# A change to a kernel

A Trainium2 kernel in raw Bass. Each change is traced through the code before it is run; then its result is given, and at the end why.

## The inputs

From the reference program:

~~~python
D_MODEL = 1024
BATCH = 1
SEQ = 256
DEPTH = 1
EPS = 1e-6
GRID_W = 64
D_MIX = D_MODEL
GLA_HEADS = 4
GLA_DK = 64
GLA_DV = 128
GLA_KEY_WIDTH = GLA_HEADS * GLA_DK
GLA_WIDTH = GLA_HEADS * GLA_DV
GLA_GATE_RANK = 16
GLA_GATE_NORM = 16.0
GLA_CHUNK = 64
ATT_HEADS = 8
ATT_KV_HEADS = 2
ATT_HEAD_DIM = 64
ATT_WIDTH = ATT_HEADS * ATT_HEAD_DIM
ATT_KV_WIDTH = ATT_KV_HEADS * ATT_HEAD_DIM
Q_BLOCK = 128
ROPE_THETA = 10000.0
N_GROUPS = 8
EXPERTS_PER_GROUP = 8
N_EXPERTS = N_GROUPS * EXPERTS_PER_GROUP
TOP_K = 2
D_EXPERT = 512
MOE_BLOCK = 128
IN_SIZES = (GLA_KEY_WIDTH, GLA_KEY_WIDTH, GLA_WIDTH, GLA_WIDTH,
            GLA_GATE_RANK, GLA_GATE_RANK,
            ATT_WIDTH, ATT_KV_WIDTH, ATT_KV_WIDTH)
D_IN = 2336
N_MEM = 256
NORM_EPS = 1e-6
NEG_INF = -1e30
MIX_WIDTH = D_MODEL
MOBA_WIDTH = MIX_WIDTH // 2
RET_WIDTH = MIX_WIDTH - MOBA_WIDTH
MOBA_HEAD_DIM = 64
MOBA_HEADS = MOBA_WIDTH // MOBA_HEAD_DIM
MOBA_BLOCK = 256
MOBA_TOPK = 3
MOBA_Q_BLOCK = 32
def setup_inputs(seed=0):
    out = dict(first_inputs(seed))
    for name, value in second_inputs(seed + 1).items():
        if name != "x":
            out[name + "_2"] = value
    return out
def setup_inputs(seed=0):
    import zlib
    import numpy as np
    out = dict(_drawn_inputs(seed))
    spreads = {}
    factors = {'gla_up_fwd_bias': 2.936,
     'gla_out_gain': 3.78,
     'q_norm_gain': 2.859,
     'k_norm_gain': 2.768,
     'b_group': 4.863,
     'b_expert': 5.897,
     'att_out_gain': 4.025,
     'norm2_gain': 2.816}
    for name, (base, spread) in spreads.items():
        noise = np.random.default_rng([zlib.crc32(name.encode()), seed]).standard_normal(out[name].shape)
        drawn = base * np.exp(spread * noise) if base else spread * noise
        out[name] = __import__('jax').numpy.asarray(drawn.astype(out[name].dtype))
    for name, factor in factors.items():
        out[name] = (out[name] * factor).astype(out[name].dtype)
    return out
~~~

## The kernel

This version passes the check below. Parts that the changes do not touch are left out, as marked.

~~~python
from contextlib import ExitStack
import numpy as np
import concourse.bass as bass
from concourse import mybir
F32 = mybir.dt.float32
I32 = mybir.dt.int32
ALU = mybir.AluOpType
ACT = mybir.ActivationFunctionType
AX = mybir.AxisListType
P = 128
SEQ, D = 256, 1024
TT = SEQ // P
KD = D // P
EPS = 1e-6
GLA_H, GLA_DK, GLA_DV, GLA_CHUNK, GLA_RANK = 4, 64, 128, 64, 16
GATE_NORM = 16.0
GQA_H, GQA_KV, HD = 8, 2, 64
NG, EPG, NE, F_EXP = 8, 8, 64, 512
D_IN = 2336
# ... lines 20 to 26 stand in the diff
KF = D_FF // P
GU_COLS = 256
N_GU = D_FF // GU_COLS
RING, SLOT = 6, 4096
TOK = 32
BATCH = 4
NB = NE // BATCH
MAX_ROUNDS = SEQ // TOK
NEG = -1e30
# ... lines 36 to 38 left out
PRE_UNITS = 10
GQA_PAIRS = [(0, 2), (1, 3), (4, 6), (5, 7)]
MOE_UNITS = [(part, q) for q in range(BATCH) for part in ("gate", "up", "down")]
assert len(MOE_UNITS) == 2 * RING
def shape_constants():
# ... lines 44 to 47 left out
    half = GLA_CHUNK // 2
# ... lines 49 to 52 left out
    cols = {
# ... lines 54 to 63 left out
        "slot": np.tile(np.arange(TOK), (P, 1)),
# ... lines 65 to 74 left out
    at, n = {}, 0
    for name, a in cols.items():
        at[name] = (n, n + a.shape[1])
        n += a.shape[1]
    c1 = np.concatenate([np.asarray(a, f) for a in cols.values()], 1)
    causal = np.where(t <= s, 0.0, NEG)
# ... lines 81 to 101 left out
def build(nc, t_in, consts, out):
    c1_at, c2_at = consts["c1_at"], consts["c2_at"]
    with ExitStack() as ctx:
# ... lines 105 to 128 left out
        def S(name):
            name = counted.get(name, (name,))[0]
            if name not in sems:
                sems[name] = ctx.enter_context(nc.semaphore(name))
            return sems[name]
        def at(name, value):
            _, base, stride = counted.get(name, (name, 0, 1))
            return S(name), base + stride * value
        ring = sb("ring", RING * SLOT)
        x = sb("x", TT * D).rearrange("p (t d) -> p t d", t=TT)
        xn = sb("xn", TT * D).rearrange("p (t d) -> p t d", t=TT)
        xT_ = sb("xT", KD * SEQ)
        xT = xT_.rearrange("p (k s) -> p k s", k=KD)
        mix_ = sb("mix", TT * D)
        mix = mix_.rearrange("p (t d) -> p t d", t=TT)
        big = sb("big", 6144)
        aux = sb("aux", 7680)
# ... lines 146 to 151 left out
        stat = sb("stat", 128)
# ... lines 153 to 156 left out
        def C2(name, lo=0, hi=None):
            a, b = c2_at[name]
            return c2[:, a + lo:(b if hi is None else a + hi)]
        ident = C1("ident")
        bank = [ctx.enter_context(nc.psum_tensor(f"bank{i}", [P, 512], F32)) for i in range(8)]
# ... lines 162 to 164 left out
        def slot(g):
            return ring[:, (g % RING) * SLOT:(g % RING + 1) * SLOT]
# ... lines 167 to 195 left out
        negmax = stat[:, 64:80]
        esum = stat[:, 80:96]
        ersum = stat[:, 96:112]
# ... lines 199 to 222 left out
        proj2 = big[:, :].rearrange("p (t c) -> p t c", t=TT)
        xn_flat = xn[:, :, :].rearrange("p t d -> p (t d)")
        c_kT = aux[:, 4096:6144].rearrange("p (k s) -> p k s", k=KD)
        c_v = aux[:, 0:2048].rearrange("p (t d) -> p t d", t=TT)
# ... lines 227 to 241 stand in the diff
        y = mix
        c_qT = big[:, 0:2048].rearrange("p (k s) -> p k s", k=KD)
        ffT = big[:, 0:KF * SEQ].rearrange("p (k s) -> p k s", k=KF)
        ff_e = xn_flat[:, 0:1024].rearrange("p (i c) -> p i c", i=4)
# ... lines 246 to 252 left out
        G2 = PRE_UNITS + len(MOE_UNITS)
        post = []
# ... lines 255 to 266 left out
        for u in range(N_GU):
            w = t_in["w_gate_up_2"][0]
            post.append(((chunks(w)[:, :, GU_COLS * u:GU_COLS * (u + 1)],
                          chunks(w)[:, :, D_FF + GU_COLS * u:D_FF + GU_COLS * (u + 1)]),
                         lambda s: s.rearrange("p (k w c) -> p k w c", k=KD, w=2), "gu_mm", 2 * u + 2))
        FF_PARTS = [(0, 8), (8, 16), (16, 22)]
        for half in range(2):
# ... lines 274 to 282 stand in the diff
            for t in range(TT):
                sp.dma_start(x[:, t, :], x_rows[:, t, :]).then_inc(S(f"x_in{t}"), 16)
            for g, (c, n) in enumerate(IN_UNITS):
                src = chunks(t_in["w_in"][0])[:, :, c:c + n]
                dst = slot(g)[:, 0:KD * n].rearrange("p (k c) -> p k c", k=KD)
                if g == 0:
                    sp.dma_start(dst[:, 0:4, :], src[:, 0:4, :]).then_inc(S("w1_first"), 16)
                    sp.dma_start(dst[:, 4:8, :], src[:, 4:8, :]).then_inc(S("w1_in0"), 16)
                else:
                    sp.dma_start(dst, src).then_inc(S(f"w1_in{g}"), 16)
            for g in range(RING, PRE_UNITS):
                sp.wait_ge(*at(*slot_read[g - RING]))
                w, u = (t_in["w_out"], OUT_G.index(g)) if g in OUT_G else (t_in["w_ckv_2"], CK_G.index(g))
                sp.dma_start(slot(g).rearrange("p (k c) -> p k c", k=KD), chunks(w[0])[:, :, 512 * u:512 * (u + 1)]
                             ).then_inc(S(f"w1_in{g % RING}"), 16)
            def moe_load(u, expert):
                part, _ = MOE_UNITS[u]
                w = t_in["w_" + part][0, expert].rearrange("e (p k) c -> p (e k c)", p=P)
                sp.dma_start(slot(PRE_UNITS + u), w).then_inc(S(f"moe_in{u % RING}"), 16)
            def moe_slot_free(u, done):
                part, q = MOE_UNITS[u - RING]
                n = done + q + 1 if u >= RING else done - BATCH + q + 1
                sp.wait_ge(*at("moe_d" if part == "down" else "moe_gu", n))
            def experts_of(b, u):
                return bass.ds(b * BATCH + MOE_UNITS[u][1], 1)
            for u in range(RING):
                if PRE_UNITS + u - RING == SCRATCH:
                    sp.wait_ge(*at("gla_o", TT))
                    sp.wait_ge(*at("gqa_pv", len(GQA_PAIRS) * TT))
                    sp.wait_ge(*at("mix_n", TT))
                else:
                    sp.wait_ge(*at(*slot_read[PRE_UNITS + u - RING]))
                moe_load(u, bass.ds(MOE_UNITS[u][1], 1))
            with sp.Fori(0, NB - 1) as b:
# ... lines 317 to 319 left out
                for u in range(RING):
                    moe_slot_free(u, b * BATCH + BATCH)
                    moe_load(u, experts_of(b + 1, u))
            for u in range(RING, 2 * RING):
                moe_slot_free(u, (NB - 1) * BATCH)
                moe_load(u, experts_of(NB - 1, u))
            sp.wait_ge(*at("rounds_ready", 1))
            rounds = sp.value_load(rounds_i[0:1, 0:1], min_val=1, max_val=MAX_ROUNDS)
            with sp.If(rounds > 1):
                with sp.Fori(1, rounds) as c, sp.Fori(0, NB) as b:
                    for u in range(2 * RING):
# ... lines 331 to 349 stand in the diff
            sp.wait_ge(*at("stored", 16 * TT))
        @block.gpsimd
        def _(pool):
            def load(dst, src, name):
                pool.dma_start(dst, src).then_inc(S(name), 16)
# ... lines 355 to 358 left out
            W = GLA_H * GLA_DK
            load(gate_up[0:16, 0:W], t_in["gla_up_fwd"][0], "gateup_in")
# ... lines 361 to 371 left out
            def rstd(name, n, width, col, ready):
                pool.wait_ge(*at(f"{name}_ss", ready))
                pool.tensor_scalar(stat[:, col:col + n], stat[:, col:col + n], 1.0 / width, EPS, ALU.mult,
                                   ALU.add).then_inc(S("pool_chain"), 1)
# ... lines 376 to 410 left out
                rstd_tile("pm", t, 38)
# ... lines 412 to 418 left out
                rstd_tile("pc", t, 50)
# ... lines 420 to 427 left out
        def _(pe):
            def transposes(name, src, t, b0=None):
                if b0 is None:
                    pe.wait_ge(*at(f"{name}_n", t + 1))
                    b0 = 4 + 2 * t
                for k in range(KD):
                    i = pe.transpose(bank[b0 + k // 4][:, (k % 4) * P:(k % 4 + 1) * P],
                                     src[:, t, k * P:(k + 1) * P], ident)
                i.then_inc(S(f"{name}_tp"), 1)
            def wait_T(name, t):
                pe.wait_ge(*at(f"{name}_Ta", t + 1))
                pe.wait_ge(*at(f"{name}_Tv", t + 1))
            def product(name, lhsT, u, t, w, n=512):
                for k in range(KD):
                    i = pe.matmul(bank[(2 * u + t) % 4][:, 0:n], lhsT[:, k, t * P:(t + 1) * P], w[:, k, :],
                                  start=(k == 0), stop=(k == KD - 1))
                i.then_inc(S(f"{name}_mm"), 1)
            def linear(name, T, lhsT, u, w, n=512):
                for t in range(TT):
                    if u == 0:
                        wait_T(T, t)
                    if u >= 2:
# ... lines 450 to 456 stand in the diff
                        for k in range(KD):
                            i = pe.matmul(bank[j0 + jj][:, m * SEQ + lo:m * SEQ + hi],
                                          w[:, k, (2 * jj + m) * P:(2 * jj + m + 1) * P], rhsT[:, k, lo:hi],
                                          start=(k == 0), stop=(k == KD - 1))
                    if hi == SEQ:
                        i.then_inc(S(f"{name}_mm"), 1)
            def attention(pe, name, units, qk, v_of, dv, pr, prT, key_tiles, score_banks, lag, before_third=None):
                NSB, NPR = len(score_banks), pr.shape[1]
                heads = units // TT
                order = [(t, h) for t in range(TT) for h in range(heads)]
# ... lines 467 to 754 left out
            with pe.Fori(0, rounds) as c, pe.Fori(0, NB) as b:
                it = c * NB + b
                def arrive(part, q):
                    u = MOE_UNITS.index((part, q))
                    pe.wait_ge(*at(f"moe_in{u % RING}", it * 32 + 16 * (u // RING + 1)))
# ... lines 760 to 770 left out
                def down(q):
# ... lines 772 to 796 left out
                for q in range(BATCH):
                    hidden_pair(q)
                    down(q)
# ... lines 800 to 802 left out
                for half in range(2):
                    for t in range(TT):
                        n = 2 * half + t
                        if n >= 2:
                            pe.wait_ge(*at("moe_xadd", it * 4 + n))
                        pe.matmul(bank[2 + n % 2][:, :], sel_gateT[:, t * P:(t + 1) * P],
# ... lines 809 to 815 stand in the diff
            def out_linear(name, T, g, next_T):
                for t in range(TT):
                    wait_T(T, t)
                    for u in range(2):
                        if t == 0:
                            post_wait(pe, g + u)
                        if (t, u) == (1, 1):
                            transposes(next_T, xn, 0)
                        product(name, xT, u, t, unit_of(g + u))
            def emptied(name, n):
                for t in range(TT):
                    pe.wait_ge(*at(f"{name}_ev{t}", n))
            pe.wait_ge(*at("moe_x", 1))
            for u in range(2):
                post_linear("cv", "mm", memT, u, u)
# ... lines 831 to 886 stand in the diff
            attention(pe, "cross", 8, lambda h, t: [(c_qT[:, 2 * h + m, t * P:(t + 1) * P], c_kT[:, 2 * h + m, :])
                                                    for m in range(2)],
                      lambda h, t, k: c_v[:, k, h * CROSS_D:(h + 1) * CROSS_D], CROSS_D, probs2, probsT2,
                      lambda t: TT, (2, 3), 1)
            for t in range(TT):
                transposes("cmix", mix, t)
# ... lines 893 to 899 stand in the diff
                                      w[:, k, gu, (j % 2) * P:(j % 2 + 1) * P],
                                      xT[:, k, lo:hi], start=(k == 0), stop=(k == KD - 1))
                if hi == SEQ:
                    i.then_inc(S("gu_mm"), 1)
            wait_T("pf", 0)
            for j in range(4):
                if j % 2 == 0:
                    post_wait(pe, 14 + j // 2)
                hidden(j, 0, P)
                if j == 1:
                    transposes("pf", xn, 1)
            wait_T("pf", 1)
            for j in range(4):
                hidden(j, P, SEQ)
            for j in range(4, KF):
                if j % 2 == 0:
# ... lines 916 to 930 stand in the diff
                    i.then_inc(S("down_mm"), 1)
        @block.scalar
        def _(act):
            A = nc.scalar.activation
            act_chain = [0]
            def link(i):
                i.then_inc(S("act_chain"), 1)
                act_chain[0] += 1
                act.wait_ge(*at("act_chain", act_chain[0]))
            def squares(name, src, col, junk, ready):
# ... lines 941 to 946 left out
            def evac_T(name, gain=None, dst=xT, tiles=range(TT), b0=(4, 6)):
                for t in tiles:
                    act.wait_ge(*at(f"{name}_tp", t + 1))
                    src = bank[b0[t]]
                    if gain is None:
                        i = A(dst[:, 0:4, t * P:(t + 1) * P], src[:, :].rearrange("p (k s) -> p k s", k=4), ACT.Copy)
                    else:
                        for k in range(4):
                            i = A(dst[:, k, t * P:(t + 1) * P], src[:, k * P:(k + 1) * P], ACT.Copy,
                                  scale=col_gain[:, gain, k:k + 1])
                    i.then_inc(S(f"{name}_Ta"), 1)
            def softmax(name, units, pr, key_tiles, score_banks, tile0_out=None):
                heads, NSB, NPR = units // TT, len(score_banks), pr.shape[1]
                for n in range(units):
                    act.wait_ge(*at(f"{name}_nm", n + 1))
                    if n >= NPR:
                        act.wait_ge(*at(f"{name}_ptp", n - NPR + 1))
                    if n == heads + 5 and tile0_out:
                        tile0_out()
                    w = key_tiles(n // heads) * P
                    src = bank[score_banks[n % NSB]][:, 0:w] if name != "moba" else pr[:, n % NPR, 0:w]
                    A(pr[:, n % NPR, 0:w], src, ACT.Exp, bias=negmax[:, n:n + 1],
                      accum_out=esum[:, n:n + 1]).then_inc(S(f"{name}_exp"), 1)
# ... lines 970 to 974 left out
            squares("n1", x, 0, mix, lambda t: act.wait_ge(*at(f"x_in{t}", 16)))
# ... lines 976 to 979 left out
            def in_evac(u):
                c, n = IN_UNITS[u]
                act.wait_ge(*at("in_mm", 2 * u + 1))
                A(proj[:, 0, c:c + n], bank[0][:, 0:n], ACT.Copy, scale=stat[:, 0:1]).then_inc(S("in_ev0"), 1)
# ... lines 984 to 1001 left out
            for i4 in range(4):
# ... lines 1003 to 1005 left out
                A(key_exp[:, i4, :, :], b.rearrange("p (t w c) -> p t w c", t=TT, w=2)[:, :, 0, :], ACT.Exp,
                  scale=-1.0 / GATE_NORM).then_inc(S("sum_exp"), 1)
# ... lines 1008 to 1018 left out
            def gqa_exp(n):
# ... lines 1020 to 1022 left out
                for j, h in enumerate(GQA_PAIRS[n % 4]):
                    c = 8 * (n // 4) + h
                    i = A(probs[:, n % 2, j * SEQ:(j + 1) * SEQ], bank[2 + n % 2][:, j * SEQ:(j + 1) * SEQ], ACT.Exp,
                          bias=negmax[:, c:c + 1], accum_out=esum[:, c:c + 1])
                i.then_inc(S("gqa_exp"), 1)
            def gla_copies(t):
                act.wait_ge(*at("gla_o", t + 1))
                for odd in range(2):
                    src = bank[6 + odd][:, 0:2 * P].rearrange("p (r d) -> p r d", r=2)
                    for dst, f, name in ((o_gla[:, t, :], ACT.Copy, "gla_oc"), (gate_tmp[:, 1, t, :], ACT.Square, "gla_sq")):
                        A(dst.rearrange("p (r o d) -> p r o d", r=2, o=2)[:, :, odd, :], src, f).then_inc(S(name), 1)
# ... lines 1034 to 1047 left out
            for t in range(TT):
                act.wait_ge(*at(f"in_ev{t}", 5))
                A(gla_sg[:, t, :], proj[:, t, C_GG:C_GG + 512], ACT.Silu).then_inc(S("gg_silu"), 1)
# ... lines 1051 to 1057 left out
            for t in range(TT):
# ... lines 1059 to 1062 left out
                A(xn[:, t, :].rearrange("p (k q) -> p q k", k=KD), x[:, t, :].rearrange("p (q k) -> p q k", k=KD), ACT.Copy,
                  scale=stat[:, 4 + t:5 + t]).then_inc(S("n2_n"), 1)
            act.wait_ge(*at("route_d", 1))
            A(rg[1], rg[0], ACT.Exp).then_inc(S("route_e"), 1)
            act.wait_ge(*at("route_d", 2))
            A(rs[6], rs[5], ACT.Exp).then_inc(S("route_e"), 1)
# ... lines 1069 to 1073 left out
            with act.Fori(0, rounds) as c, act.Fori(0, NB) as b:
                it = c * NB + b
                act.wait_ge(*at("moe_selT_tp", it + 1))
                A(sel_gateT, bank[5][:, 0:SEQ], ACT.Copy).then_inc(S("moe_selT"), 1)
# ... lines 1078 to 1081 left out
                for q in range(BATCH):
                    act.wait_ge(*at("moe_gu", it * BATCH + q + 1))
                    A(eg[:, q % 2, :], bank[q % 2][:, 0:P], ACT.Silu).then_inc(S("moe_e"), 1)
                    act.wait_ge(*at("moe_d", it * BATCH + q + 1))
                    for m in range(2):
                        i = A(y_batch[TOK * q:TOK * (q + 1), SEQ * m:SEQ * (m + 1)],
                              bank[6 + q % 2][TOK * m:TOK * (m + 1), 0:SEQ], ACT.Copy)
                    i.then_inc(S("moe_y_a"), 1)
            squares("fin", x, 6, mix, lambda t: act.wait_ge(*at("moe_x", 1)))
            def evac_even(name, n, dst_of, bank_of, scale=1.0):
                for u in range(n):
                    act.wait_ge(*at(f"{name}_mm", 2 * u + 1))
                    A(dst_of(u), bank_of(u), ACT.Copy, scale=scale).then_inc(S(f"{name}_ev0"), 1)
            def two_chunks(dst, j):
                return dst[:, 2 * j:2 * j + 2, :].rearrange("p k s -> p (k s)")
# ... lines 1097 to 1126 stand in the diff
            def y_square(name, of, col, t):
                act.wait_ge(*at(f"{name}_ev{t}", 2))
                square(of, y, col, xn, t)
            def y_and_next(name, of, col, nx, next_col, gain):
                y_half(name, 0)
                for t in range(TT):
                    y_square(name, of, col, t)
                    act.wait_ge(*at(f"{of}_x", t + 1))
                    square(nx, x, next_col, mix, t)
# ... lines 1136 to 1141 left out
            for j in range(KF):
# ... lines 1143 to 1145 left out
                A(ff_e[:, j % 4, :], bank[j % 4][:, 0:SEQ], ACT.Silu).then_inc(S("ff_silu"), 1)
# ... lines 1147 to 1150 left out
        def _(dve):
            V = nc.vector
            dve_chain = [0]
            def link(i):
                i.then_inc(S("dve_chain"), 1)
                dve_chain[0] += 1
                dve.wait_ge(*at("dve_chain", dve_chain[0]))
# ... lines 1158 to 1166 left out
            def evac_T(name, gain=None, dst=xT, tiles=range(TT), b0=(4, 6)):
                for t in tiles:
                    dve.wait_ge(*at(f"{name}_tp", t + 1))
                    src = bank[b0[t] + 1]
# ... lines 1171 to 1176 left out
            def attend(name, units, prT, key_tiles, maximum, lag, output):
                heads = units // TT
                for n in range(units + lag):
                    if n < units:
                        dve.wait_ge(*at(f"{name}_sc", n + 1))
                        maximum(n)
                    if n == heads + lag + 1:
                        output(0)
                    if n >= lag:
                        m = n - lag
                        dve.wait_ge(*at(f"{name}_ptp", m + 1))
                        if m >= 2:
                            dve.wait_ge(*at(f"{name}_pv", m - 1))
                        w = key_tiles(m // heads) * P
                        V.tensor_copy(prT[:, m % 2, 0:w], bank[6 + m % 2][:, 0:w]).then_inc(S(f"{name}_PT"), 1)
                output(1)
            def plain_max(name, score_banks):
                return lambda n: V.tensor_reduce(negmax[:, n:n + 1], bank[score_banks[n % len(score_banks)]][:, 0:SEQ], AX.X, ALU.max,
                                                 negate=True).then_inc(S(f"{name}_nm"), 1)
# ... lines 1196 to 1403 left out
            link(V.tensor_scalar(rounds_f[0:1, 0:7], C1("rounds")[0:1, :], rs[3][0:1, 0:1], 1.0, ALU.is_lt, ALU.add,
                                 accum_out=rounds_f[0:1, 7:8]))
            V.tensor_copy(rounds_i[0:1, 0:1], rounds_f[0:1, 7:8]).then_inc(S("rounds_ready"), 1)
            link(V.tensor_copy(slots_now, C1("slot")))
# ... lines 1408 to 1414 left out
            with dve.Fori(0, rounds) as c:
                with dve.Fori(0, NB) as b:
# ... lines 1417 to 1435 left out
                    V.tensor_tensor(xg[:, 4:8, :], bank[3][:, :].rearrange("p (k s) -> p k s", k=4),
                                    moe_gain[:, 4:8].unsqueeze(2).to_broadcast([P, 4, P]), ALU.mult).then_inc(S("moe_xg_v"), 1)
# ... lines 1438 to 1451 left out
                    for n in range(4):
                        half, t = n // 2, n % 2
                        xs = x[:, t, half * 512:(half + 1) * 512]
                        dve.wait_ge(*at("moe_cmb", it * 4 + n + 1))
                        V.tensor_tensor(xs, xs, bank[2 + n % 2][:, :], ALU.add).then_inc(S("moe_xadd"), 1)
                    assert links[0] == LINKS
                V.tensor_scalar(slots_now, slots_now, float(TOK), None, ALU.add).then_inc(S("moe_round"), 1)
                dve.wait_ge(*at("moe_round", c + 1))
            dve.wait_ge(*at("moe_xadd", rounds * (4 * NB) + 1))
            V.memset(stat[:, 121:122], 0.0).then_inc(S("moe_x"), 1)
            dve.wait_ge(*at("finalgain_in", 16))
            scaled("fin", x, 6, row_gain[:, 1, :], x, "x_final")
            def evac_odd(name, n, dst_of, bank_of, scale=None):
                for u in range(n):
                    dve.wait_ge(*at(f"{name}_mm", 2 * u + 2))
                    if scale is None:
                        i = V.tensor_copy(dst_of(u), bank_of(u))
                    else:
                        i = V.tensor_scalar(dst_of(u), bank_of(u), scale, None, ALU.mult)
                    i.then_inc(S(f"{name}_ev1"), 1)
            def two_chunks(dst, j):
                return dst[:, 2 * j:2 * j + 2, :].rearrange("p k s -> p (k s)")
            scaled("pm", x, 38)
            evac_odd("cv", 2, lambda u: c_v[:, 1, 512 * u:512 * (u + 1)], lambda u: bank[(2 * u + 1) % 4][:, :])
# ... lines 1476 to 1543 stand in the diff
                link(V.scalar_tensor_tensor(y[:, t, :], y[:, t, :], stat[:, col + t:col + t + 1], row_gain[:, row, :],
                                            ALU.mult, ALU.mult))
                V.tensor_tensor(x[:, t, :], x[:, t, :], y[:, t, :], ALU.add).then_inc(S(signal), 1)
# ... lines 1547 to 1599 left out
~~~

## The check

Each version is built for the chip and then run in the instruction-level simulator with its race detector on. The run must end, and the outputs must be finite and agree with the reference within bounds. A version can fail by a data race, a semaphore race, a deadlock, NaN or inf, wrong values, a read of memory that it has not written, or a refusal by the build. The simulator fills memory that was never written with NaN and refuses most reads of bytes that still belong to an earlier tile.

## Change 1, to the kernel above

~~~diff
--- before.py
+++ after.py
@@ -20,7 +20,11 @@
 C_GQ, C_GK, C_GV, C_GG, C_Z, C_AQ, C_AK, C_AV = 0, 256, 512, 1024, 1536, 1568, 2080, 2208
 D_IN2 = 3072
 C_MQ, C_MK, C_MV, C_RQ, C_RK, C_RV, C_RG = 0, 512, 1024, 1536, 1792, 2048, 2560
-IN2_UNITS = [C_MQ, C_MK, C_RQ, C_MV, C_RV, C_RG]
+IN2_UNITS = [C_MQ, C_MK, C_MV, C_RQ, C_RV, C_RG]
+MOBA_GROUPS = [(0, (0, 2, 4, 6)), (0, (1, 3, 5, 7)), (1, (0, 2)), (1, (4, 6)), (1, (1, 3)), (1, (5, 7))]
+POST_SLOTS = (4, 5, 0, 1, 2)
+POST_SCRATCH = 3
+POST_RING = len(POST_SLOTS)
 MOBA_H, RET_H, RET_DK, RET_DV = 8, 4, 64, 128
 CROSS_H, CROSS_D = 4, 256
 D_FF = 2816
@@ -227,15 +231,17 @@
         mem = row_gain
         mem_junk = aux[:, 1024:3072].rearrange("p (t d) -> p t d", t=TT)
         memT = c2[:, :].rearrange("p (k s) -> p k s", k=KD)
-        m_qT = xT_[:, 0:1024].rearrange("p (r s) -> p r s", r=4)
-        m_kT = xT_[:, 1024:2048].rearrange("p (r s) -> p r s", r=4)
+        post_scratch = slot(POST_SCRATCH)
+        m_qT = post_scratch[:, 0:1024].rearrange("p (r s) -> p r s", r=4)
+        m_kT = post_scratch[:, 1024:2048].rearrange("p (r s) -> p r s", r=4)
+        m_probs = post_scratch[:, 2048:3072].rearrange("p (i c) -> p i c", i=2)
+        m_probsT = post_scratch[:, 3072:3584]
         r_qT = aux[:, 2048:2560].rearrange("p (r s) -> p r s", r=2)
         r_kT = aux[:, 2560:3072].rearrange("p (r s) -> p r s", r=2)
         probs2 = aux[:, 3072:3584].rearrange("p (i c) -> p i c", i=2)
-        m_probs = aux[:, 6912:7680].rearrange("p (i c) -> p i c", i=3)
         probsT2 = aux[:, 3584:4096].rearrange("p (i c) -> p i c", i=2)
         r_scores = aux[:, 6144:7680].rearrange("p (h c) -> p h c", h=RET_H)
-        r_square = aux[:, 6144:7168].rearrange("p (t c) -> p t c", t=TT)
+        r_square = post_scratch[:, 2048:3072].rearrange("p (t c) -> p t c", t=TT)
         rope_tmp = xn_flat.rearrange("p (n t c) -> p n t c", n=4, t=TT)
         ret_o = xn_flat[:, 0:1024].rearrange("p (t c) -> p t c", t=TT)
         ret_g = xn_flat[:, 1024:2048].rearrange("p (t c) -> p t c", t=TT)
@@ -274,9 +280,11 @@
             for n, (k0, k1) in enumerate(FF_PARTS):
                 post.append((chunks(t_in["w_down_2"][0])[:, k0:k1, 512 * half:512 * half + 512],
                              lambda s, m=k1 - k0: s[:, 0:512 * m].rearrange("p (k c) -> p k c", k=m),
-                             "down_mm", 2 * TT))
+                             "down_mm", TT * (half + 1)))
+        def post_slot(u):
+            return slot(POST_SLOTS[u % POST_RING])
         def post_wait(eng, u):
-            eng.wait_ge(*at(f"w2_in{u % RING}", 32 * (u // RING + 1)))
+            eng.wait_ge(*at(f"w2_in{u % POST_RING}", 32 * (u // POST_RING + 1)))
         block = ctx.enter_context(nc.Block())
         @block.sync
         def _(sp):
@@ -331,19 +339,19 @@
                         moe_slot_free(u, c * NE + b * BATCH)
                         moe_load(u, experts_of(b, u))
             for u, (src, view, signal, value) in enumerate(post):
-                if u < RING:
-                    part, q = MOE_UNITS[u + RING]
+                if u < POST_RING:
+                    part, q = MOE_UNITS[RING + (POST_SLOTS[u] - G2) % RING]
                     sp.wait_ge(S("moe_d" if part == "down" else "moe_gu"), rounds * NE + (q + 2 - BATCH))
                 else:
-                    sp.wait_ge(*at(post[u - RING][2], post[u - RING][3]))
-                dst = view(slot(G2 + u))
+                    sp.wait_ge(*at(post[u - POST_RING][2], post[u - POST_RING][3]))
+                dst = view(post_slot(u))
                 if isinstance(src, tuple):
                     for w in range(2):
-                        sp.dma_start(dst[:, :, w, :], src[w]).then_inc(S(f"w2_in{u % RING}"), 16)
+                        sp.dma_start(dst[:, :, w, :], src[w]).then_inc(S(f"w2_in{u % POST_RING}"), 16)
                 else:
                     h = src.shape[1] // 2
-                    sp.dma_start(dst[:, 0:h, :], src[:, 0:h, :]).then_inc(S(f"w2_in{u % RING}"), 16)
-                    sp.dma_start(dst[:, h:, :], src[:, h:, :]).then_inc(S(f"w2_in{u % RING}"), 16)
+                    sp.dma_start(dst[:, 0:h, :], src[:, 0:h, :]).then_inc(S(f"w2_in{u % POST_RING}"), 16)
+                    sp.dma_start(dst[:, h:, :], src[:, h:, :]).then_inc(S(f"w2_in{u % POST_RING}"), 16)
             for t in range(TT):
                 sp.wait_ge(*at("ffn_x", t + 1))
                 sp.dma_start(out_rows[:, t, :], x[:, t, :]).then_inc(S("stored"), 16)
@@ -450,7 +458,7 @@
                         pe.wait_ge(*at(f"{name}_ev{t}", u - 1))
                     product(name, lhsT, u, t, w, n)
             def linear_T(name, g, rhsT, j0=0, tiles=slice(0, SEQ)):
-                w = slot(g).rearrange("p (k c) -> p k c", k=KD)
+                w = post_slot(g).rearrange("p (k c) -> p k c", k=KD)
                 lo, hi = tiles.start, tiles.stop
                 for jj in range(2):
                     for m in range(2):
@@ -809,7 +817,7 @@
                                   y_batch[:, half * 512:(half + 1) * 512], start=True, stop=True
                                   ).then_inc(S("moe_cmb"), 1)
             def unit_of(g):
-                return slot(G2 + g).rearrange("p (k c) -> p k c", k=KD)
+                return post_slot(g).rearrange("p (k c) -> p k c", k=KD)
             def post_linear(name, T, lhsT, u, g):
                 post_wait(pe, g)
                 linear(name, T, lhsT, u, unit_of(g))
@@ -831,56 +839,127 @@
             for t in range(TT):
                 transposes("pm", xn, t)
             emptied("cv", 2)
-            for u in range(6):
-                if u == 5:
-                    emptied("in2", 5)
-                    pe.wait_ge(*at("rope", 1))
-                    for w, c0 in enumerate((C_MQ, C_MK)):
-                        for r in range(4):
-                            for t in range(TT):
-                                i = pe.transpose(bank[4 + 2 * w + r // 2][:, (r % 2) * SEQ + t * P:(r % 2) * SEQ + (t + 1) * P],
-                                                 proj2[:, t, c0 + r * P:c0 + (r + 1) * P], ident)
-                            if r % 2 == 1:
-                                i.then_inc(S("m_tp"), 1)
+            def in2_products():
+                for u in range(6):
+                    post_wait(pe, 2 + u)
+                    w = unit_of(2 + u)
+                    for t in range(TT):
+                        if u == 0:
+                            wait_T("pm", t)
+                        else:
+                            pe.wait_ge(*at(f"in2_ev{t}", u))
+                        for k in range(KD):
+                            i = pe.matmul(bank[t][:, :], xT[:, k, t * P:(t + 1) * P], w[:, k, :], start=(k == 0),
+                                          stop=(k == KD - 1))
+                            if k == KD - 1:
+                                i.then_inc(S("in2_mm"), 1)
+                            yield
+            in2_steps = in2_products()
+            def project2(n):
+                for _ in range(n):
+                    next(in2_steps)
+            project2(38)
+            pe.wait_ge(*at("rope", 1))
+            for w, c0 in enumerate((C_MQ, C_MK)):
+                for r in range(4):
+                    for t in range(TT):
+                        i = pe.transpose(bank[2 + 2 * w + r // 2][:, (r % 2) * SEQ + t * P:(r % 2) * SEQ + (t + 1) * P],
+                                         proj2[:, t, c0 + r * P:c0 + (r + 1) * P], ident)
+                    if r % 2 == 1:
+                        i.then_inc(S("m_tp"), 1)
+            project2(6)
+            def moba_scores(n):
+                if n >= 2:
+                    pe.wait_ge(*at("moba_nm", n - 1))
+                t, heads = MOBA_GROUPS[n]
+                w = (t + 1) * P
+                for j, h in enumerate(heads):
+                    o = 64 * (h % 2)
+                    i = pe.matmul(bank[2 + n % 2][:, j * w:(j + 1) * w], m_qT[o:o + 64, h // 2, t * P:(t + 1) * P],
+                                  m_kT[o:o + 64, h // 2, 0:w], start=True, stop=True)
+                i.then_inc(S("moba_sc"), 1)
+            def moba_turn(n):
+                pe.wait_ge(*at("moba_exp", n + 1))
+                if n >= 1:
+                    pe.wait_ge(*at("moba_PT", n))
+                for c in range(4):
+                    i = pe.transpose(bank[4][:, c * P:(c + 1) * P], m_probs[:, n % 2, c * P:(c + 1) * P], ident)
+                i.then_inc(S("moba_ptp"), 1)
+            def moba_values(n):
+                pe.wait_ge(*at("moba_PT", n + 1))
+                if n == 0:
+                    for t in range(TT):
+                        pe.wait_ge(*at(f"in2_ev{t}", 3))
+                if n == 2:
+                    pe.wait_ge(*at("moba_o", 1))
+                t, heads = MOBA_GROUPS[n]
+                for j, h in enumerate(heads):
+                    for k in range(t + 1):
+                        i = pe.matmul(bank[5][:, h * HD:(h + 1) * HD], m_probsT[:, ((t + 1) * j + k) * P:((t + 1) * j + k + 1) * P],
+                                      proj2[:, k, C_MV + h * HD:C_MV + (h + 1) * HD], start=(k == 0), stop=(k == t))
+                i.then_inc(S("moba_pv"), 1)
+            def ret_scores(h):
+                r, o = h // 2, 64 * (h % 2)
+                if h == 0:
+                    pe.wait_ge(*at("r_T", 2))
+                if h >= 2:
+                    pe.wait_ge(*at("ret_decayed", h - 1))
+                b = bank[6 + h % 2]
+                pe.matmul(b[:, 0:SEQ], r_kT[o:o + 64, r, 0:P], r_qT[o:o + 64, r, :], start=True, stop=True)
+                pe.matmul(b[:, SEQ:SEQ + P], r_kT[o:o + 64, r, P:SEQ], r_qT[o:o + 64, r, P:SEQ], start=True,
+                          stop=True).then_inc(S("ret_sc"), 1)
+            pe.wait_ge(*at("m_T", 4))
+            for n in range(8):
+                if n < 6:
+                    moba_scores(n)
+                if n >= 2:
+                    moba_values(n - 2)
+                if 1 <= n < 7:
+                    moba_turn(n - 1)
+                project2(5)
+                if n == 5:
                     pe.wait_ge(*at("rope", 2))
                     for w, c0 in enumerate((C_RQ, C_RK)):
                         for r in range(2):
                             for t in range(TT):
-                                i = pe.transpose(bank[w][:, r * SEQ + t * P:r * SEQ + (t + 1) * P],
+                                i = pe.transpose(bank[6 + w][:, r * SEQ + t * P:r * SEQ + (t + 1) * P],
                                                  proj2[:, t, c0 + r * P:c0 + (r + 1) * P], ident)
                         i.then_inc(S("r_tp"), 1)
-                post_linear("in2", "pm", xT, u, 2 + u)
-            emptied("in2", 6)
-            pe.wait_ge(*at("r_T", 2))
-            for h in range(RET_H):
-                r, o = h // 2, 64 * (h % 2)
-                pe.matmul(bank[h][:, 0:SEQ], r_kT[o:o + 64, r, 0:P], r_qT[o:o + 64, r, :], start=True, stop=True)
-                pe.matmul(bank[h][:, SEQ:SEQ + P], r_kT[o:o + 64, r, P:SEQ], r_qT[o:o + 64, r, P:SEQ], start=True,
-                          stop=True).then_inc(S("ret_sc"), 1)
+                if n >= 6:
+                    ret_scores(2 * (n - 6))
+                    ret_scores(2 * (n - 6) + 1)
+            project2(4)
             pe.wait_ge(*at("ret_decayed", RET_H))
+            for t in range(TT):
+                pe.wait_ge(*at(f"in2_ev{t}", 5))
             for t in range(TT):
                 for h in range(RET_H):
                     for k in range(t + 1):
                         c = t * P if k == 0 else SEQ
-                        i = pe.matmul(bank[t][:, h * P:(h + 1) * P], r_scores[:, h, c:c + P],
+                        i = pe.matmul(bank[6 + t][:, h * P:(h + 1) * P], r_scores[:, h, c:c + P],
                                       proj2[:, k, C_RV + h * P:C_RV + (h + 1) * P], start=(k == 0), stop=(k == t))
                 i.then_inc(S("ret_o"), 1)
-            pe.wait_ge(*at("m_T", 4))
-            attention(pe, "moba", 16, lambda h, t: (m_qT[64 * (h % 2):64 * (h % 2) + 64, h // 2, t * P:(t + 1) * P],
-                                                    m_kT[64 * (h % 2):64 * (h % 2) + 64, h // 2, :]),
-                      lambda h, t, k: proj2[:, k, C_MV + h * HD:C_MV + (h + 1) * HD], HD, m_probs, probsT2,
-                      lambda t: t + 1, (2, 3, 0, 1), 2, lambda: pe.wait_ge(*at("ret_oc", TT)))
-            pe.wait_ge(*at("mix2_n", TT))
-            for t in range(TT):
-                transposes("mix2", mix, t)
-            out_linear("out2", "mix2", 8, "pc")
+            project2(6)
+            transposes("mix2", mix, 0)
+            project2(2)
+            emptied("in2", 6)
+            for t in range(TT):
+                wait_T("mix2", t)
+                for u in range(2):
+                    if t == 0:
+                        post_wait(pe, 8 + u)
+                    if (t, u) == (0, 1):
+                        transposes("mix2", mix, 1)
+                    if (t, u) == (1, 1):
+                        transposes("pc", xn, 0)
+                    product("out2", xT, u, t, unit_of(8 + u))
             emptied("out2", 2)
             for t in range(TT):
                 wait_T("pc", t)
                 for u in range(2):
                     if t == 0:
                         post_wait(pe, 10 + u)
-                    linear_T("cq", G2 + 10 + u, xT, 2 * u, slice(t * P, (t + 1) * P))
+                    linear_T("cq", 10 + u, xT, 2 * u, slice(t * P, (t + 1) * P))
                     if (t, u) == (0, 0):
                         transposes("pc", xn, 1)
             emptied("cq", 2)
@@ -893,7 +972,7 @@
             out_linear("co", "cmix", 12, "pf")
             emptied("co", 2)
             def hidden(j, lo, hi):
-                w = slot(G2 + 14 + j // 2).rearrange("p (k w c) -> p k w c", k=KD, w=2)
+                w = post_slot(14 + j // 2).rearrange("p (k w c) -> p k w c", k=KD, w=2)
                 for gu in range(2):
                     for k in range(KD):
                         i = pe.matmul(bank[j % 4][:, gu * SEQ + lo:gu * SEQ + hi],
@@ -916,15 +995,15 @@
                     post_wait(pe, 14 + j // 2)
                 pe.wait_ge(*at("ff_h", j - 3))
                 hidden(j, 0, SEQ)
-            for t in range(TT):
-                for half in range(2):
+            for half in range(2):
+                for t in range(TT):
                     for n, (k0, k1) in enumerate(FF_PARTS):
                         g = 14 + N_GU + 3 * half + n
                         if t == 0:
                             post_wait(pe, g)
                         if (t, half) == (0, 0):
                             pe.wait_ge(*at("ff_h", k1))
-                        w = slot(G2 + g)[:, 0:512 * (k1 - k0)].rearrange("p (k c) -> p k c", k=k1 - k0)
+                        w = post_slot(g)[:, 0:512 * (k1 - k0)].rearrange("p (k c) -> p k c", k=k1 - k0)
                         for k in range(k0, k1):
                             i = pe.matmul(bank[4 + 2 * half + t][:, :], ffT[:, k, t * P:(t + 1) * P], w[:, k - k0, :],
                                           start=(k == 0), stop=(k == KF - 1))
@@ -1097,30 +1176,45 @@
             squares("pm", x, 38, mix, lambda t: act.wait_ge(*at("x_final", t + 1)))
             evac_even("cv", 2, lambda u: c_v[:, 0, 512 * u:512 * (u + 1)], lambda u: bank[(2 * u) % 4][:, :])
             evac_T("pm", 1)
-            evac_even("in2", 5, lambda u: proj2[:, 0, IN2_UNITS[u]:IN2_UNITS[u] + 512], lambda u: bank[(2 * u) % 4][:, :])
-            act.wait_ge(*at("r_tp", 1))
-            A(two_chunks(r_qT, 0), bank[0][:, :], ACT.Copy).then_inc(S("r_T"), 1)
-            act.wait_ge(*at("in2_mm", 11))
-            A(proj2[:, 0, IN2_UNITS[5]:IN2_UNITS[5] + 512], bank[2][:, :], ACT.Copy).then_inc(S("in2_ev0"), 1)
+            def in2_evac(u):
+                act.wait_ge(*at("in2_mm", 2 * u + 1))
+                A(proj2[:, 0, IN2_UNITS[u]:IN2_UNITS[u] + 512], bank[0][:, :], ACT.Copy).then_inc(S("in2_ev0"), 1)
+            def moba_exp(n):
+                act.wait_ge(*at("moba_nm", n + 1))
+                t, heads = MOBA_GROUPS[n]
+                w = (t + 1) * P
+                for j, h in enumerate(heads):
+                    c = MOBA_H * t + h
+                    p = m_probs[:, n % 2, j * w:(j + 1) * w]
+                    i = A(p, p, ACT.Exp, bias=negmax[:, c:c + 1], accum_out=esum[:, c:c + 1])
+                i.then_inc(S("moba_exp"), 1)
+            in2_evac(0)
+            in2_evac(1)
             for r in range(2):
                 act.wait_ge(*at("m_tp", r + 1))
-                if r == 0:
-                    act.wait_ge(*at("in2_mm", 12))
-                A(two_chunks(m_qT, r), bank[4 + r][:, :], ACT.Copy, scale=HD ** -0.5).then_inc(S("m_T"), 1)
+                A(two_chunks(m_qT, r), bank[2 + r][:, :], ACT.Copy, scale=HD ** -0.5).then_inc(S("m_T"), 1)
+            in2_evac(2)
+            moba_exp(0)
+            moba_exp(1)
+            in2_evac(3)
+            for n in range(2, 6):
+                moba_exp(n)
+            in2_evac(4)
+            act.wait_ge(*at("r_tp", 1))
+            A(two_chunks(r_qT, 0), bank[6][:, :], ACT.Copy).then_inc(S("r_T"), 1)
+            in2_evac(5)
+            for t in range(TT):
+                act.wait_ge(*at("ret_o", t + 1))
+                A(r_square[:, t, :], bank[6 + t][:, :], ACT.Square).then_inc(S("ret_sq"), 1)
+                A(ret_o[:, t, :], bank[6 + t][:, :], ACT.Copy).then_inc(S("ret_oc"), 1)
             act.wait_ge(*at("rope", 2))
-            act.wait_ge(*at("in2_ev0", 6))
-            act.wait_ge(*at("in2_ev1", 6))
-            A(ret_g, proj2[:, :, C_RG:C_RG + 512], ACT.Silu).then_inc(S("rg_silu"), 1)
-            act.wait_ge(*at("ret_o", TT))
-            for t in range(TT):
-                A(r_square[:, t, :], bank[t][:, :], ACT.Square).then_inc(S("ret_sq"), 1)
-            for t in range(TT):
-                A(ret_o[:, t, :], bank[t][:, :], ACT.Copy).then_inc(S("ret_oc"), 1)
-            softmax("moba", 16, m_probs, lambda t: t + 1, (2, 3, 0, 1))
+            for t in range(TT):
+                act.wait_ge(*at(f"in2_ev{t}", 6))
+                A(ret_g[:, t, :], proj2[:, t, C_RG:C_RG + 512], ACT.Silu).then_inc(S("rg_silu"), 1)
             evac_T("mix2")
             def y_half(name, t):
                 for u in range(2):
-                    act.wait_ge(*at(f"{name}_mm", 2 * t + u + 1))
+                    act.wait_ge(*at(f"{name}_mm", 2 * u + t + 1 if name == "down" else 2 * t + u + 1))
                     A(y[:, t, 512 * u:512 * (u + 1)], bank_y(name, u, t)[:, :], ACT.Copy).then_inc(S(f"{name}_ev{t}"), 1)
             def bank_y(name, u, t):
                 return bank[4 + 2 * u + t] if name == "down" else bank[(2 * u + t) % 4]
@@ -1476,68 +1570,100 @@
             evac_T("pm", 1)
             def in2_evac(u):
                 dve.wait_ge(*at("in2_mm", 2 * u + 2))
-                V.tensor_copy(proj2[:, 1, IN2_UNITS[u]:IN2_UNITS[u] + 512], bank[(2 * u + 1) % 4][:, :]
+                V.tensor_copy(proj2[:, 1, IN2_UNITS[u]:IN2_UNITS[u] + 512], bank[1][:, :]
                               ).then_inc(S("in2_ev1"), 1)
-            for u in range(3):
-                in2_evac(u)
-            dve.wait_ge(*at("in2_ev0", 3))
-            dve.wait_ge(*at("in2_ev1", 3))
             dve.wait_ge(*at("c2_in", 16))
-            for c0, nh, hw, name in ((C_MQ, 2 * MOBA_H, 8, "moba"), (C_RQ, 2 * RET_H, 32, "ret")):
+            def rope(c0, nh, hw, name):
                 v = proj2[:, :, c0:c0 + nh * HD].rearrange("p t (h d) -> p t h d", d=HD)
                 lo, hi = v[:, :, :, 0:hw], v[:, :, :, hw:2 * hw]
                 cos, sin = (C2(f"{name}_{f}").rearrange("p (t d) -> p t d", t=TT).unsqueeze(2)
                             .to_broadcast([P, TT, nh, hw]) for f in ("cos", "sin"))
                 tmp = [rope_tmp[:, n, :, 0:nh * hw].rearrange("p t (h d) -> p t h d", d=hw) for n in range(4)]
-                if name == "ret":
-                    dve.wait_ge(*at("rope", 1))
                 for n, (a, b) in enumerate(((lo, cos), (hi, sin), (hi, cos), (lo, sin))):
                     i = V.tensor_tensor(tmp[n], a, b, ALU.mult)
                 link(i)
                 link(V.tensor_tensor(lo, tmp[0], tmp[1], ALU.subtract))
                 V.tensor_tensor(hi, tmp[2], tmp[3], ALU.add).then_inc(S("rope"), 1)
-                in2_evac(3 if name == "moba" else 4)
-            dve.wait_ge(*at("r_tp", 2))
-            V.tensor_copy(two_chunks(r_kT, 0), bank[1][:, :]).then_inc(S("r_T"), 1)
-            in2_evac(5)
+            def moba_max(n):
+                t, heads = MOBA_GROUPS[n]
+                w, c = (t + 1) * P, MOBA_H * t + heads[0]
+                dve.wait_ge(*at("moba_sc", n + 1))
+                if n >= 2:
+                    dve.wait_ge(*at("moba_ptp", n - 1))
+                p = m_probs[:, n % 2, :].rearrange("p (j s) -> p j s", s=w)
+                link(V.tensor_tensor(p, bank[2 + n % 2][:, :].rearrange("p (j s) -> p j s", s=w),
+                                     C2("causal", 2 * P - w, 2 * P).unsqueeze(1).to_broadcast([P, len(heads), w]), ALU.add))
+                V.tensor_reduce(negmax[:, c:c + 2 * len(heads) - 1:2], p, AX.X, ALU.max, negate=True
+                                ).then_inc(S("moba_nm"), 1)
+            def moba_PT(n):
+                dve.wait_ge(*at("moba_ptp", n + 1))
+                if n >= 1:
+                    dve.wait_ge(*at("moba_pv", n))
+                V.tensor_copy(m_probsT, bank[4][:, :]).then_inc(S("moba_PT"), 1)
+            def moba_output(t):
+                dve.wait_ge(*at("moba_pv", 2 if t == 0 else 6))
+                link(V.reciprocal(ersum[:, 8 * t:8 * t + 8], esum[:, 8 * t:8 * t + 8]))
+                V.tensor_tensor(mix[:, t, 0:512].rearrange("p (h d) -> p h d", d=HD),
+                                bank[5][:, :].rearrange("p (h d) -> p h d", d=HD),
+                                ersum[:, 8 * t:8 * t + 8].unsqueeze(2).to_broadcast([P, 8, HD]), ALU.mult
+                                ).then_inc(S("moba_o"), 1)
             W = SEQ + P
-            for h in range(RET_H):
+            def ret_decay(h):
                 dve.wait_ge(*at("ret_sc", h + 1))
-                V.tensor_tensor(r_scores[:, h, :], bank[h][:, 0:W], C2("decay", h * W, (h + 1) * W), ALU.mult
+                V.tensor_tensor(r_scores[:, h, :], bank[6 + h % 2][:, 0:W], C2("decay", h * W, (h + 1) * W), ALU.mult
                                 ).then_inc(S("ret_decayed"), 1)
+            in2_evac(0)
+            in2_evac(1)
+            dve.wait_ge(*at("in2_ev0", 2))
+            dve.wait_ge(*at("in2_ev1", 2))
+            rope(C_MQ, 2 * MOBA_H, 8, "moba")
             for r in range(2):
                 dve.wait_ge(*at("m_tp", 3 + r))
-                V.tensor_copy(two_chunks(m_kT, r), bank[6 + r][:, :]).then_inc(S("m_T"), 1)
+                V.tensor_copy(two_chunks(m_kT, r), bank[4 + r][:, :]).then_inc(S("m_T"), 1)
+            in2_evac(2)
+            moba_max(0)
+            moba_max(1)
+            moba_PT(0)
+            moba_max(2)
+            moba_PT(1)
+            moba_max(3)
+            moba_output(0)
+            moba_PT(2)
+            in2_evac(3)
+            moba_max(4)
+            moba_PT(3)
+            dve.wait_ge(*at("rope", 1))
+            dve.wait_ge(*at("in2_ev0", 4))
+            dve.wait_ge(*at("in2_ev1", 4))
+            rope(C_RQ, 2 * RET_H, 32, "ret")
+            moba_max(5)
+            moba_PT(4)
+            dve.wait_ge(*at("r_tp", 2))
+            V.tensor_copy(two_chunks(r_kT, 0), bank[7][:, :]).then_inc(S("r_T"), 1)
+            moba_PT(5)
+            ret_decay(0)
+            ret_decay(1)
+            in2_evac(4)
+            moba_output(1)
+            ret_decay(2)
+            ret_decay(3)
             dve.wait_ge(*at("ret_sq", TT))
             V.tensor_reduce(stat[:, 40:48], r_square[:, :, :].rearrange("p t (h d) -> p (t h) d", h=RET_H), AX.X,
                             ALU.add).then_inc(S("ret_ss"), 1)
             dve.wait_ge(*at("ret_ss", 1))
-            def ret_output():
-                dve.wait_ge(*at("ret_rstd", 1))
-                ro = ret_o[:, :, :].rearrange("p t (h d) -> p (t h) d", h=RET_H)
-                dve.wait_ge(*at("ret_oc", TT))
-                link(V.tensor_tensor(ro, ro, stat[:, 40:48].unsqueeze(2).to_broadcast([P, TT * RET_H, RET_DV]), ALU.mult))
-                dve.wait_ge(*at("rg_silu", 1))
-                link(V.tensor_tensor(mix[:, :, 512:1024], ret_o, ret_g, ALU.mult))
-            def masked_max(n):
-                w = (n // MOBA_H + 1) * P
-                link(V.tensor_tensor_reduce(m_probs[:, n % 3, 0:w], bank[(2, 3, 0, 1)[n % 4]][:, 0:w], C2("causal", 2 * P - w, 2 * P),
-                                            1.0, -3e38, ALU.add, ALU.max, ersum[:, n:n + 1]))
-                V.tensor_scalar(negmax[:, n:n + 1], ersum[:, n:n + 1], -1.0, None, ALU.mult).then_inc(S("moba_nm"), 1)
-            def moba_output(t):
-                if t == 0:
-                    ret_output()
-                dve.wait_ge(*at("moba_pv", MOBA_H * (t + 1)))
-                link(V.reciprocal(ersum[:, 8 * t:8 * t + 8], esum[:, 8 * t:8 * t + 8]))
-                V.tensor_tensor(mix[:, t, 0:512].rearrange("p (h d) -> p h d", d=HD),
-                                bank[4 + t][:, :].rearrange("p (h d) -> p h d", d=HD),
-                                ersum[:, 8 * t:8 * t + 8].unsqueeze(2).to_broadcast([P, 8, HD]), ALU.mult
-                                ).then_inc(S("mix2_n"), 1)
-            attend("moba", 16, probsT2, lambda t: t + 1, masked_max, 2, moba_output)
+            dve.wait_ge(*at("ret_rstd", 1))
+            ro = ret_o[:, :, :].rearrange("p t (h d) -> p (t h) d", h=RET_H)
+            dve.wait_ge(*at("ret_oc", TT))
+            link(V.tensor_tensor(ro, ro, stat[:, 40:48].unsqueeze(2).to_broadcast([P, TT * RET_H, RET_DV]), ALU.mult))
+            for t in range(TT):
+                if t == 1:
+                    in2_evac(5)
+                dve.wait_ge(*at("rg_silu", t + 1))
+                V.tensor_tensor(mix[:, t, 512:1024], ret_o[:, t, :], ret_g[:, t, :], ALU.mult).then_inc(S("mix2_n"), 1)
             evac_T("mix2")
             def y_half(name, bank_of):
                 for u in range(2):
-                    dve.wait_ge(*at(f"{name}_mm", 2 + u + 1))
+                    dve.wait_ge(*at(f"{name}_mm", 2 * u + 2 if name == "down" else 2 + u + 1))
                     V.tensor_copy(y[:, 1, 512 * u:512 * (u + 1)], bank_of(u)[:, :]).then_inc(S(f"{name}_ev1"), 1)
             def add_normed(of, col, row, signal, t):
                 dve.wait_ge(*at(f"{of}_rstd", t + 1))
~~~

### Trace

1. Hunks in order.
 - Constants: `IN2_UNITS` becomes MQ, MK, MV, RQ, RV, RG; `MOBA_GROUPS` and a five-slot post ring (4,5,0,1,2) appear, with slot 3 as scratch.
 - Views: m_qT, m_kT, m_probs, m_probsT and r_square move into slot 3.
 - SP loop, `linear_T`, `unit_of`, `hidden` use `post_slot`; `post_wait` uses `POST_RING`; in the post list the `down_mm` releases change.
 - PE: in2 becomes a generator on banks 0,1; MoBA uses banks 2–5, retention 6,7; out2 is interleaved; down is half-major.
 - ACT and DVE: matching evacuations, `moba_*`, `ret_*`, new `down_mm` thresholds.

2. Do the first five post loads wait for the right MoE reads? G2 = 10 + 12 = 22. (4-22)%6 = 0 gives unit 6, and slots 5,0,1,2 give units 7,8,9,10. MoE unit u sits in slot (10+u)%6: units 6..10 are slots 4,5,0,1,2. The mapping agrees.

3. Who still owns slot 3 when ACT writes m_qT? Its last MoE load is unit 11, whose arrival and reads belong to PE's last `down(3)`. ACT writes m_qT after `m_tp`, which a later PE transpose increments, and the TensorE page says matmuls complete in order. No post load names slot 3. Offsets are 0:1024, 1024:2048, 2048:3072, 3072:3584, inside 4096. r_square shares 2048:3072 with m_probs, but is written after `ret_o`, behind turn 5 on PE.

4. Post semaphores: unit u increments `w2_in{u%5}` by 32, and `post_wait` asks 32*(u//5+1). Unit 5 waits post[0], unit 30 waits post[25]. The latter is down half 0, `down_mm` ≥ 2, reached before half 1 needs unit 30. Units 25..29 wait on gate/up units 20..24. No cycle.

5. Generator total: 6*2*8 = 96 steps. Calls are 38 + 6 + 8*5 + 4 + 6 + 2 = 96, so no StopIteration and nothing left over. Each (u,t) increments `in2_mm` before its yield. u=0 waits `pm_T`; u≥1 waits `in2_ev{t}` ≥ u, so bank t is empty before reuse. Other work placed between a group's matmuls targets banks 2–7, so its start flags leave bits in 0,1 alone.

6. Prologue: 38 steps finish units 0,1 and six matmuls of unit 2. DVE ropes columns 0:1024 after both ev counts reach 2. PE transposes Q to banks 2,3 and K to 4,5. ACT reads bank 2+r at `m_tp` r+1, DVE bank 4+r at 3+r. Banks 4,5 held pm tile 0, emptied at `wait_T`; 2,3 held cv, emptied. PE waits `m_T` 4 before scores.

7. Loop, n=0: scores into bank 2, steps reach 49. Step 49 needs in2_ev0 ≥ 3; ACT evacuates unit 2 right after m_qT, `in2_mm` 5 having come at step 40. n=1: turn 0 needs exp 1, hence nm 1, hence DVE past `in2_evac(2)`, `in2_mm` 6 at step 48. That holds. n=2: values 0 needs PT 1; DVE has max0, max1, PT0, all ready.

8. Middle, n=3: turn 2 needs exp 3, behind ACT `in2_evac(3)` at `in2_mm` 7, step 56; n=2 ended at 59. n=4: values 2 waits `moba_o` 1; DVE output(0) needs pv 2, from n=3. max3 needs ptp 2, from n=2. DVE `in2_evac(3)` needs step 64, reached at the end of n=3. n=5: values 3 needs PT3, available before the second rope; `rope` 2 needs both ev counts at 4, already possible.

9. End, n=6: max5 needs sc 6 and ptp 4; PT4 needs ptp 5 and pv 4. Turn 5 follows exp 6. ret_scores(0) needs `r_T` 2; ACT's preceding `in2_evac(4)` needs step 72, passed. n=7: values 5 needs PT5, placed before the decays. DVE `in2_evac(4)` needs step 80; the loop's last call reaches 84, and of the evacuation counts step 81 needs only in2_ev0 5. No cycle.

10. MoBA data: tile 0 puts four 128-wide heads in 512 columns, tile 1 two 256-wide. negmax slices are 0:7:2, 1:8:2, 8:11:2, 12:15:2, 9:12:2, 13:16:2, matching ACT's c = 8t+h. Transposed block (t+1)j+k agrees with the four blocks. max n≥2 waits ptp n-1 before overwriting m_probs; PT n waits pv n. Bank 5 sees each head's k chain consecutively; the PSUM page says a start clears bits, not other columns' data. Each group has one head parity, so its scores do not mix row tiles in one bank. The tensor_tensor has one PSUM input, which VectorE may take.

11. Does mix2's evacuation overwrite xT still needed? mix2 tile 0 is transposed after 94 steps. The two remaining matmuls read u=5, t=1, k=6,7, columns 128:256; `evac_T` tile 0 writes 0:128, and u=5,t=0 ended at step 88. Tile 1 is transposed after those two matmuls. Closed by the column ranges.

12. Does that transpose hang? mix2_n 1 needs rg_silu 1, needs in2_ev0 6, needs step 88, before it. DVE's `in2_evac(5)` comes after mix2_n 1 and waits for step 96, issued just after the transpose. mix2_n 2 follows rg_silu 2. Banks 4,5 were read by PT5 and output(1), earlier on DVE; banks 6,7 by ACT before ret_oc.

13. Retention: ret_o in bank 6+t follows four decays; in2_ev 5 covers RV. ret_o and ret_g overwrite rope_tmp only after rope 2. The moba half of mix precedes mix2_n on DVE's in-order queue.

14. Down: completions are (h0,t0)=1, (h0,t1)=2, (h1,t0)=3, (h1,t1)=4. ACT waits 1,3; DVE 2,4. Banks 4+2*half+t agree.

15. `linear_T` now maps g through `post_slot`. The printed caller passes 10+u, correct. The pre-phase ck code is left out; a call there with a `CK_G` index would read another slot. The printed lines show no such call. The semaphore alias table is left out too.

16. Forecast: the riskiest new access is the mix2 tile 0 write into xT beside unfinished in2 matmuls, closed by the disjoint column ranges and the 94-step count. No fault follows from the printed lines; the remaining doubt is the unseen ck caller. A pass is expected.

Verdict before the run: it passes the check (chance of passing: 72 in 100).

### Result

The version passed the check. It also gave the right result on a Trainium2 chip.

## Why change 1 passed

A near version failed with a data race:

~~~text
RaceCondition: Single-core race (core 0)
WRITE(aux) without proper synchronization with prior op READ(aux) which is PE instruction #4119, but this WRITE is only synchronized with PE instructions through #4118.
Prior Instruction I-1655 :  PE Matmult out=[dt.float32@bank7_set:[[512, 128], [1, 128]]] in=[dt.float32@big_set+2048:[[6144, 128], [1, 128]], dt.float32@aux_set+6272:[[7680, 128], [1, 128]]] start_tensor_calc=True stop_tensor_calc=False tile_size=(128, 128) tile_position=(0, 0) 
[cut]
~~~

From that version to this one:

~~~diff
--- before.py
+++ after.py
@@ -242,5 +242,5 @@
         probsT2 = aux[:, 3584:4096].rearrange("p (i c) -> p i c", i=2)
         r_scores = aux[:, 6144:7680].rearrange("p (h c) -> p h c", h=RET_H)
-        r_square = aux[:, 6144:7168].rearrange("p (t c) -> p t c", t=TT)
+        r_square = post_scratch[:, 2048:3072].rearrange("p (t c) -> p t c", t=TT)
         rope_tmp = xn_flat.rearrange("p (n t c) -> p n t c", n=4, t=TT)
         ret_o = xn_flat[:, 0:1024].rearrange("p (t c) -> p t c", t=TT)
~~~

The easiest place to break was `A(r_square[:, t, :], bank[6 + t][:, :], ACT.Square)`. The change weakens its wait from `ret_o` at `TT` to `t + 1`, so ACT squares tile 0 while PE may still be multiplying tile 1 from `r_scores`, `aux[:, 6144:7680]`. The deciding line puts `r_square` in `post_scratch[:, 2048:3072]`, apart from `r_scores`.

The near version kept it at `aux[:, 6144:7168]`. Its message names a PE read of `aux_set+6272` into `bank7_set`, with `big_set+2048`. That is tile 1, head 0, k = 0: 6144 + 128, bank 6 + 1, `C_RV` = 2048. PE #4118 is likely the last tile 0 matmul, which raises `ret_o` to 1; #4119 follows it. The write is likely tile 0's square, columns 6144:6656; the cut message does not identify it. The kernel before the change had the same overlap, protected by `act.wait_ge(*at("ret_o", TT))`.

The new place reuses `m_probs`. PE's last transpose of it precedes `ret_o`, and the `moba_nm` waits put DVE's accesses before ACT's last exponentials. The rule, that a read must finish before an overlapping write, comes from the message.

The trace in hindsight. The forecast was right. Step 3 came closest to the deciding place: it cleared the new `r_square` address against `m_probs`, "behind turn 5". Neither it nor step 13 set the earlier `ret_o` release against PE's tile 1 reads of `r_scores`, the hazard that the move removes; the pass was reached without that reason. The recount gives 38 + 6 + 40 + 4 + 6 + 2 = 96 steps, with unit 5, tile 0 ending at step 88. Step 15 rested on left-out lines; the pass settles its doubt over the `ck` caller and the alias table for these inputs. The pass also bears out the no-deadlock finding of steps 7 to 12.

To carry over. When a wait for all tiles becomes a wait per tile, check each buffer written after it for overlap with operands that the producer still reads for later tiles.
